# A change to a kernel

A Trainium2 kernel in raw Bass. Each change is traced through the code before it is run; then its result is given, and at the end why.

## The inputs

From the reference program:

~~~python
D_MODEL = 1024
BATCH = 1
SEQ = 256
DEPTH = 2
GRID_W = 64
CTX_LEN = 256
QBLK = 128
EPS = 1e-6
NEG_INF = -1e30
ROPE_DIM = 64
ROPE_BASE = 10000.0
N_MOD = 9
FFN_DIM = 2816
FFN_RES = 0.5
N_BRANCH = 3
DIFF_D = 64
DIFF_HEADS = D_MODEL // (2 * DIFF_D)
DIFF_V = 2 * DIFF_D
WIN_HEAD_DIM = 64
WIN_Q_HEADS = D_MODEL // WIN_HEAD_DIM
WIN_KV_HEADS = WIN_Q_HEADS // 4
WIN_GROUP = WIN_Q_HEADS // WIN_KV_HEADS
WINDOW = 128
WIN_SCALE = WIN_HEAD_DIM ** -0.5
MLA_HEADS = D_MODEL // 128
MLA_Q_RANK = 384
MLA_KV_RANK = 256
MLA_NOPE = 128
MLA_ROPE = ROPE_DIM
MLA_V = 128
MLA_SCALE = (MLA_NOPE + MLA_ROPE) ** -0.5
MIX_SPLITS = (
    DIFF_HEADS * 2 * DIFF_D,
    DIFF_HEADS * 2 * DIFF_D,
    DIFF_HEADS * DIFF_V,
    WIN_Q_HEADS * WIN_HEAD_DIM,
    WIN_KV_HEADS * WIN_HEAD_DIM,
    WIN_KV_HEADS * WIN_HEAD_DIM,
    MLA_Q_RANK,
    MLA_KV_RANK,
    MLA_ROPE,
    N_BRANCH * D_MODEL,
)
MIX_IN = sum(MIX_SPLITS)
_drawn_inputs = setup_inputs
def setup_inputs(seed: int = 0) -> dict:
    key = jax.random.key(seed)
    ks = jax.random.split(key, 19)
    nrm = lambda k, shape, scale: scale * jax.random.normal(k, shape, jnp.float32)
    return {
        'x': nrm(ks[0], (BATCH, SEQ, D_MODEL), 1.0),
        'c': nrm(ks[1], (BATCH, D_MODEL), 1.0),
        'ctx': nrm(ks[2], (BATCH, CTX_LEN, D_MODEL), 1.0),
        'c_ctx': nrm(ks[3], (D_MODEL,), 1.0),
        'ada_w': nrm(ks[4], (DEPTH, D_MODEL, N_MOD * D_MODEL), 0.3 * D_MODEL ** -0.5),
        'ada_b': nrm(ks[5], (DEPTH, N_MOD * D_MODEL), 0.02),
        'norm_g': 1.0 + nrm(ks[6], (DEPTH, 6, D_MODEL), 0.02),
        'ffn_w_in': nrm(ks[7], (DEPTH, 2, D_MODEL, 2 * FFN_DIM), D_MODEL ** -0.5),
        'ffn_w_out': nrm(ks[8], (DEPTH, 2, FFN_DIM, D_MODEL), FFN_DIM ** -0.5),
        'mix_w_in': nrm(ks[9], (DEPTH, D_MODEL, MIX_IN), D_MODEL ** -0.5),
        'diff_lambda': nrm(ks[10], (DEPTH, 4, DIFF_D), 0.1),
        'diff_subln_g': 1.0 + nrm(ks[11], (DEPTH, DIFF_V), 0.02),
        'win_sink': nrm(ks[12], (DEPTH, WIN_Q_HEADS), 0.5),
        'mla_q_norm_g': 1.0 + nrm(ks[13], (DEPTH, MLA_Q_RANK), 0.02),
        'mla_kv_norm_g': 1.0 + nrm(ks[14], (DEPTH, MLA_KV_RANK), 0.02),
        'mla_w_uq': nrm(ks[15], (DEPTH, MLA_Q_RANK, MLA_HEADS * (MLA_NOPE + MLA_ROPE)), MLA_Q_RANK ** -0.5),
        'mla_w_ukv': nrm(ks[16], (DEPTH, MLA_KV_RANK, MLA_HEADS * (MLA_NOPE + MLA_V)), MLA_KV_RANK ** -0.5),
        'branch_w': nrm(ks[17], (DEPTH, N_BRANCH, D_MODEL, D_MODEL), D_MODEL ** -0.5),
        'mix_w_out': nrm(ks[18], (DEPTH, D_MODEL, D_MODEL), D_MODEL ** -0.5),
    }
def setup_inputs(seed=0):
    import zlib
    import numpy as np
    out = dict(_drawn_inputs(seed))
    spreads = {}
    factors = {'norm_g': 5.389,
     'diff_lambda': 5.383,
     'diff_subln_g': 8.0,
     'win_sink': 8.0,
     'mla_q_norm_g': 8.0,
     'mla_kv_norm_g': 8.0}
    for name, (base, spread) in spreads.items():
        noise = np.random.default_rng([zlib.crc32(name.encode()), seed]).standard_normal(out[name].shape)
        drawn = base * np.exp(spread * noise) if base else spread * noise
        out[name] = jnp.asarray(drawn.astype(out[name].dtype))
    for name, factor in factors.items():
        out[name] = (out[name] * factor).astype(out[name].dtype)
    return out
~~~

## The kernel

This version passes the check below. Parts that the changes do not touch are left out, as marked.

~~~python
from contextlib import ExitStack
import numpy as np
import concourse.bass as bass
from concourse import mybir
F32 = mybir.dt.float32
F32R = mybir.dt.float32r
ALU = mybir.AluOpType
ACT = mybir.ActivationFunctionType
AX_X = mybir.AxisListType.X
P = 128
D = 1024
KC = D // P
S = 256
T = 512
LAYERS = 2
# ... lines 16 to 20 left out
EPS = 1e-6
NEG = -1e30
WINDOW = 128
Q_RANK, KV_RANK = 384, 256
QC, KVC = Q_RANK // P, KV_RANK // P
# ... lines 26 to 33 left out
STAT, ADA_BANK = 5, 6
# ... lines 35 to 41 left out
        self.c, self.step, self.i = c, step, i
# ... lines 43 to 58 left out
def wait(eng, sem, value):
    if isinstance(value, int) and value <= 0:
        return
    eng.wait_ge(sem, value)
# ... lines 63 to 66 left out
        self.kind, self.layer, self.src, self.tokens, self.first = kind, layer, src, tokens, first
        self.iters, self.groups, self.tiles, self.adds = iters, groups, tiles, dict(adds or {})
        self.sub, self.post, self.pre, self.vectors = sub, post, pre, vectors
        self.per_tile, self.dst, self.cols, self.x, self.kpg = per_tile, dst, cols, x, kpg
        self.mode, self.blocks, self.nq, self.r = mode, blocks, nq, r
        self.peel_first = self.peel_last = False
def make_plan():
    plan = []
    def add(kind, layer, **kw):
# ... lines 76 to 90 left out
    for layer in range(LAYERS):
        last = layer == LAYERS - 1
        nq = S if last else T
        def ffn(sub, tokens):
            made = vectors[(layer, sub)]
# ... lines 96 to 137 left out
    at = {}
    g = n = 0
    for ph in plan:
        ph.g, ph.n, ph.at = g, n, dict(at)
# ... lines 142 to 156 left out
    next(ph for ph in products if ph.kind == "rope").peel_first = True
    products[-1].peel_last = True
    return plan, g
def build(nc, io, silu_rows, out):
    plan, all_groups = make_plan()
    lambda_init = [0.8 - 0.6 * float(np.exp(-0.3 * l)) for l in range(LAYERS)]
    with ExitStack() as ctx:
# ... lines 164 to 178 left out
        inv = sb("inv", [P, T])
        tmp = sb("tmp", [P, 2, T])
        acc = sb("acc", [P, T])
# ... lines 182 to 185 left out
        subg = sb("subg", [P, LAYERS])
        lat_g = sb("lat_g", [P, LAYERS, QC + KVC])
# ... lines 188 to 203 left out
        def at(name, shape, offset, dt=F32):
            assert offset + int(np.prod(shape[1:])) * 4 <= arena_bytes, name
            return nc.alloc_sbuf_tensor_at(name, shape, dt, offset=arena_at + offset)
        KB = 1024
        shift_w = at("shift_w", [P, KC, D], 0)
        scale_w = at("scale_w", [P, KC, D], 32 * KB)
        ghi = at("ghi", [P, FC, T], 0, F32R)
        glo = at("glo", [P, FC, T], FC * T * 4, F32R)
        qk = at("qk", [P, 16, T], 0)
        q = qk[:, 0:8, :]
        k = qk[:, 8:16, :]
        yhi = at("yhi", [P, 8, T], 0, F32R)
        v = at("v", [P, 4, D], 32 * KB)
        ylo = at("ylo", [P, 8, T], 48 * KB, F32R)
        lat = at("lat", [P, QC + KVC, T], 78 * KB)
        lhi = at("lhi", [P, QC + KVC, T], 48 * KB, F32R)
# ... lines 220 to 225 stand in the diff
            return ctx.enter_context(nc.semaphore(name))
        raw_loaded = [sem(f"raw_loaded{s}") for s in range(RAW)]
        shift_w_loaded = [sem(f"shift_w_loaded{s}") for s in range(KC // ADA_PAIR)]
        scale_w_loaded = [sem(f"scale_w_loaded{s}") for s in range(KC // ADA_PAIR)]
        ada_loaded = [sem(f"ada_loaded{s}") for s in range(ADA_RING)]
        x_loaded = sem("x_loaded")
        c_loaded = sem("c_loaded")
        consts_loaded = sem("consts_loaded")
        consts_made = sem("consts_made")
        silu_c = sem("silu_c")
        silu_rows_made = sem("silu_rows_made")
        silu_rows_stored = sem("silu_rows_stored")
        c_all_loaded = sem("c_all_loaded")
        c_spread = sem("c_spread")
        hi_ready = sem("hi_ready")
        lo_ready = sem("lo_ready")
        group_used = sem("group_used")
        bank_free = [sem(f"bank_free{b}") for b in range(BANKS)]
        first_shift = sem("first_shift")
        ada_dot = sem("ada_dot")
# ... lines 246 to 258 stand in the diff
            first = 1 if ph.peel_first else 0
            last = 1 if ph.peel_last else 0
            if ph.iters == 1 or ph.groups % RAW:
                for i in range(ph.iters):
                    body(i)
# ... lines 264 to 274 left out
        def base(ph, name):
            return ph.at.get(name, 0)
# ... lines 277 to 321 left out
        def rope_dst(ph, i, j, cols):
            if ph.dst == "kr":
                return kr[:, cols]
            t = {"q": q, "k": k, "qk": qk, "qr": qr}[ph.dst]
# ... lines 326 to 332 left out
        mods_flat = mods[:, :, :, :, :].rearrange("p l m c s -> p (l m c s)")
        ada_b_flat = ada_b[:, :, :, :, :].rearrange("p l m c s -> p (l m c s)")
        def scale_or_gate(eng, l, m):
            sub, part = divmod(m, 3)
            g = norm_g[:, l, 2 * sub + part - 1, :, :]
# ... lines 338 to 343 stand in the diff
            return 0 if qt < S // P else S // P
        def turns(ph):
            return 1 if ph.mode == "a" else 2
        def turned(ph, u, n):
            if ph.mode == "a":
                return tmp[:, u % 2, :]
            return (acc, inv)[n][:, :] if u % 2 else tmp[:, n, :]
        def outputs(ph, b):
            if ph.mode == "b":
                return [(b, ps[:, 6 + b % 2, 0:ph.nq])]
            return [(2 * b + n, ps[:, 6 + n, 0:ph.nq]) for n in range(2)]
        def act_attention(act, ph, inverse):
            units, nq = ph.units, ph.nq
            scale = MLA_SCALE if ph.mode == "c" else HEAD_SCALE
            def exp(u):
                e, nk = u % 2, T - keys(units[u][1]) * P
                act.wait_ge(done["bias"], base(ph, "bias") + u + 1)
                wait(act, done["turned"], base(ph, "turned") + u - 1 if u >= 2 else 0)
                if ph.mode == "b":
                    act.activation(se[:, e, :], sd[:, e, :], ACT.Exp)
                for n in range(2):
                    last = act.activation(prob[:, e, n, 0:nk], ps[:, 2 * e + n, 0:nk], ACT.Exp,
                                          bias=nb[:, e, n:n + 1], scale=scale, accum_out=sm[:, e, n:n + 1])
                last.then_inc(done["exp"], 1)
            def turned_copy(u):
                nk = T - keys(units[u][1]) * P
                act.wait_ge(done["turned"], base(ph, "turned") + u + 1)
                wait(act, done["pv"], base(ph, "pv") + u - 1 if u >= 2 else 0)
                for n in range(turns(ph)):
                    last = act.activation(turned(ph, u, n)[:, 0:nk], ps[:, 4 + n, 0:nk], ACT.Copy)
# ... lines 374 to 376 left out
            for s in range(len(units) + 4):
                for b in range(ph.blocks):
                    if ph.mode == "a" and s == last_unit(ph, b) + 4:
                        act.wait_ge(done["ynorm"], base(ph, "ynorm") + b + 1)
                        act.activation(yhi[:, b, 0:nq], acc[:, 0:nq], ACT.Copy).then_inc(done["yhi"], 1)
                    if ph.mode != "a" and s == last_unit(ph, b) + 2:
                        act.wait_ge(done["pv"], base(ph, "pv") + last_unit(ph, b) + 1)
                        for c, src in outputs(ph, b):
                            last = act.activation(yhi[:, c, 0:nq], src, ACT.Copy)
                        last.then_inc(done["yhi"], 1)
                if s < len(units):
                    turned_copy(s)
                for b in range(ph.blocks):
                    if ph.mode == "a" and s == last_unit(ph, b) + 2:
                        act.wait_ge(done["pv"], base(ph, "pv") + last_unit(ph, b) + 1)
                        wait(act, done["ylo"], base(ph, "ylo") + b)
                        act.activation(acc[:, 0:nq], ps[:, 6 + b % 2, 0:nq], ACT.Square).then_inc(done["asq"], 1)
# ... lines 394 to 397 left out
        def dve_attention(dve, ph, step):
            units, nq, l = ph.units, ph.nq, ph.layer
            scale = MLA_SCALE if ph.mode == "c" else HEAD_SCALE
            def biases(u):
# ... lines 402 to 404 left out
                step(dve.tensor_reduce(mx[:, e, :], ps[:, 2 * e:2 * e + 2, 0:nk], AX_X, ALU.max, negate=True))
                if ph.mode == "b":
                    negs = nsink[:, l, 2 * b:2 * b + 2]
                    step(dve.scalar_tensor_tensor(nb[:, e, :], mx[:, e, :], scale, negs, ALU.mult, ALU.min))
                    dve.tensor_tensor(sd[:, e, :], sink[:, l, 2 * b:2 * b + 2], nb[:, e, :], ALU.add)\
                       .then_inc(done["bias"], 1)
                else:
                    dve.tensor_scalar(nb[:, e, :], mx[:, e, :], scale, None, ALU.mult).then_inc(done["bias"], 1)
            def normalize(u):
                e, nk = u % 2, T - keys(units[u][1]) * P
                dve.wait_ge(done["exp"], base(ph, "exp") + u + 1)
                if ph.mode == "b":
                    step(dve.tensor_tensor(sm[:, e, :], sm[:, e, :], se[:, e, :], ALU.add))
                step(dve.reciprocal(rc[:, e, :], sm[:, e, :]))
                p0, p1 = prob[:, e, 0, 0:nk], prob[:, e, 1, 0:nk]
                if ph.mode == "a":
                    step(dve.tensor_scalar(p1, p1, rc[:, e, 1:2], lam[:, l:l + 1], ALU.mult, ALU.mult))
                    dve.scalar_tensor_tensor(p0, p0, rc[:, e, 0:1], p1, ALU.mult, ALU.subtract)\
                       .then_inc(done["prob"], 1)
                else:
                    dve.tensor_scalar(p0, p0, rc[:, e, 0:1], None, ALU.mult)
                    dve.tensor_scalar(p1, p1, rc[:, e, 1:2], None, ALU.mult).then_inc(done["prob"], 1)
# ... lines 427 to 429 left out
            for s in range(len(units) + 4):
                for b in range(ph.blocks):
                    if ph.mode != "a" and s == last_unit(ph, b) + 2:
                        dve.wait_ge(done["yhi"], base(ph, "yhi") + b + 1)
                        for c, src in outputs(ph, b):
                            last = dve.tensor_tensor(ylo[:, c, 0:nq], src, yhi[:, c, 0:nq].bitcast(F32),
                                                     ALU.subtract)
# ... lines 437 to 455 stand in the diff
                e, kc = u % 2, keys(units[u][1])
                nk = T - kc * P
                cols, ks = slice(qt * P, (qt + 1) * P), slice(kc * P, T)
                wait(pe, done["exp"], base(ph, "exp") + u - 1 if u >= 2 else 0)
                for n in range(2):
                    o = ps[:, 2 * e + n, 0:nk]
                    half = slice(64 * n, 64 * n + 64)
                    if ph.mode == "c":
                        pe.matmul(o, q[:, 2 * b + n, cols], k[:, 2 * b + n, ks], start=True, stop=False)
                        last = pe.matmul(o, qr[half, b, cols], kr[half, ks], start=False, stop=True)
                    else:
                        kb = b if ph.mode == "a" else b // 4
                        masked = ph.mode == "b" and kc == 0
                        last = pe.matmul(o, q[half, b, cols], k[half, kb, ks], start=True, stop=not masked)
                        if masked:
                            other = (1 - qt) * P
                            last = pe.matmul(ps[:, 2 * e + n, other:other + P], ident[:, :], mask[:, qt, :],
                                             start=False, stop=True)
                last.then_inc(done["score"], 1)
            def turn(u):
                e, nk = u % 2, T - keys(units[u][1]) * P
                pe.wait_ge(done["prob"], base(ph, "prob") + u + 1)
                wait(pe, done["pt"], base(ph, "pt") + u if u else 0)
                for n in range(turns(ph)):
                    for c in range(nk // P):
                        cs = slice(c * P, (c + 1) * P)
                        last = pe.transpose(ps[:, 4 + n, cs], prob[:, e, n, cs], ident[:, :])
                last.then_inc(done["turned"], 1)
            def weighted(u):
# ... lines 485 to 487 left out
                if qt == 0:
                    if ph.mode == "a":
                        wait(pe, done["ynorm"], base(ph, "ynorm") + b - 1 if b >= 2 else base(ph, "ynorm"))
                        wait(pe, done["ylo"], base(ph, "ylo") if b < 2 else 0)
                    else:
                        before = b if ph.mode == "c" else b - 1
                        wait(pe, done["ylo"], base(ph, "ylo") + before if before > 0 else base(ph, "ylo"))
                for n in range(turns(ph)):
                    to = 6 + (n if ph.mode == "c" else b % 2)
                    rows = slice(64 * n, 64 * n + 64) if ph.mode == "b" else slice(0, P)
                    first = {"a": b, "b": b // 4, "c": 2 * b + n}[ph.mode] * P + rows.start
                    vs = slice(first, first + rows.stop - rows.start)
                    for kc in range(kc0, T // P):
                        last = pe.matmul(ps[rows, to, qt * P:(qt + 1) * P], v[:, kc, vs],
# ... lines 502 to 506 left out
            for s in range(len(units) + 3):
                if s < len(units):
                    turn(s)
                if s + 2 < len(units):
                    scores(s + 2)
                if 1 <= s <= len(units):
                    weighted(s - 1)
# ... lines 514 to 520 stand in the diff
            for b in range(ph.blocks):
                pool.wait_ge(done["yhi"], base(ph, "yhi") + b + 1)
                pool.tensor_tensor(ylo[:, b, 0:ph.nq], acc[:, 0:ph.nq], yhi[:, b, 0:ph.nq].bitcast(F32),
                                   ALU.subtract).then_inc(done["ylo"], 1)
        @block.sync
        def _(sp):
            sp.dma_start(cvec[:, :, :], io["cvec"]).then_inc(c_loaded, 16)
            sp.dma_start(c_all[:, :], io["c_rows"].to_broadcast([P, 2 * D])).then_inc(c_all_loaded, 16)
# ... lines 529 to 533 left out
            small = [(ada_b, "ada_b"), (norm_g, "norm_g"), (dlam, "dlam"), (subg, "subg"), (lat_g, "lat_g"),
                     (cos, "cos"), (sin, "sin"), (ident, "ident"), (mask, "mask")]
            for dst, name in small:
                sp.dma_start(dst[tuple([slice(None)] * len(dst.shape))], io[name]).then_inc(consts_loaded, 16)
# ... lines 538 to 544 left out
            def group_loads(ph, i):
                for j in range(ph.groups):
                    g = Idx(ph.g + j, ph.groups, i)
                    wait(sp, lo_ready, g.val(1 - RAW))
# ... lines 549 to 553 left out
            for c in range(KC):
                name, count = residual(plan[-1], c)
                sp.wait_ge(done[name], count)
# ... lines 557 to 559 left out
        def _(pool):
            def add_square(n, number, tokens):
                pool.wait_ge(done["sq"], n.val(1))
                wait(pool, done["acc"], n.val())
                pool.tensor_tensor(acc[:, 0:tokens], acc[:, 0:tokens], tmp[:, number, 0:tokens], ALU.add)\
                    .then_inc(done["acc"], 1)
# ... lines 566 to 571 left out
            def feed_modulation_vectors(ph):
                pool.wait_ge(done["xlo"], base(ph, "xlo"))
                pool.wait_ge(silu_rows_stored, 16)
                pool.dma_start(c_all[:, :], silu_rows.to_broadcast([P, 2 * D])).then_inc(c_spread, 16)
# ... lines 576 to 588 left out
            for ph in plan:
                if ph.vectors:
                    feed_modulation_vectors(ph)
                if ph.kind == "norm" and ph.post:
                    for n, c in enumerate(POOL_CHUNKS):
                        pool.wait_ge(done["gated"], base(ph, "gated") + c + 1)
                        pool.tensor_tensor(x[:, c, 0:ph.tokens], x[:, c, 0:ph.tokens], work[:, c, 0:ph.tokens],
                                           ALU.add).then_inc(done["xp"], 1)
                if ph.kind == "y":
                    pool.wait_ge(done["stat"], base(ph, "stat"))
                    if "ylo" in ph.at:
                        pool.wait_ge(done["ylo"], base(ph, "ylo"))
                    pool.memset(acc[:, :], 0.0).then_inc(acc_zero, 1)
# ... lines 602 to 607 left out
                if ph.kind == "attn" and ph.mode == "a":
                    pool_attention(pool, ph)
                if ph.kind == "rope":
                    def body(i, ph=ph):
                        for j in range(ph.tiles):
# ... lines 613 to 615 left out
                            wait(pool, done["rope"], r.val(-1))
                            pool.tensor_tensor(acc[:, r.ring(2) * S:(r.ring(2) + 1) * S],
                                               tmp[:, r.ring(2), 0:S], cos[:, :], ALU.mult).then_inc(rope_mul, 1)
# ... lines 619 to 622 left out
        def _(act):
            steps = 0
# ... lines 625 to 629 left out
            def split_hi(g):
                if isinstance(g.i, int) and g.val() >= all_groups:
                    return
                act.wait_ge(raw_loaded[g.ring(RAW)], g.lap(RAW, 1) * 16)
                wait(act, group_used, g.val(1 - SPLIT))
                act.activation(whi[:, g.ring(SPLIT), :], raw[:, g.ring(RAW), :], ACT.Copy).then_inc(hi_ready, 1)
            def inverse(dst, bank, tokens, width, stat, name="stat"):
# ... lines 637 to 645 stand in the diff
                act.activation(tmp[:, number, 0:tokens], src, ACT.Square).then_inc(done["sq"], 1)
            use_table(SILU)
            act.wait_ge(c_loaded, 16)
            act.activation(cvec[:, :, :], cvec[:, :, :], ACT.Silu).then_inc(silu_c, 1)
            act.wait_ge(c_all_loaded, 16)
# ... lines 651 to 653 left out
            for ph in plan:
                tk = ph.tokens
                if ph.kind == "norm":
                    if ph.post:
                        inverse(inv[:, 0:tk], STAT, tk, D, base(ph, "stat") + 1)
                    if ph.pre:
                        for c in range(KC):
                            if ph.post:
                                name, count = residual(ph, c)
                                act.wait_ge(done[name], count)
                            elif c == 0:
                                act.wait_ge(x_loaded, 16)
                            if c < 2:
                                wait(act, done["acc"], base(ph, "acc"))
                            else:
                                act.wait_ge(done["xsum"], base(ph, "xsum") + c - 1)
                            act.activation(tmp[:, c % 2, 0:tk], x[:, c, 0:tk], ACT.Square)\
                               .then_inc(done["xsq"], 1)
                        if not ph.post:
                            split_hi(Idx(0, 0, 0))
                        inverse(inv[:, 0:tk], STAT, tk, D, base(ph, "xsum") + KC, "xsum")
                        l, sub = ph.pre
                        for c in range(KC):
                            act.wait_ge(done["scaled"], base(ph, "scaled") + c + 1)
                            for s in streams(tk):
# ... lines 679 to 681 left out
                    if not ph.post:
# ... lines 683 to 702 left out
                elif ph.kind == "y":
                    use_table(LN_EXP)
                    if ph.src == "ffn_out":
                        act.wait_ge(done["glo"], base(ph, "glo"))
                        act.wait_ge(done["made"], base(ph, "made"))
# ... lines 708 to 723 left out
                elif ph.kind == "rope":
                    for b in range(BANKS):
                        act.wait_ge(bank_free[b], tiles_before(ph, b))
                    wait(act, done["m"], base(ph, "m"))
                    def body(i, ph=ph, tk=tk):
                        for j in range(ph.tiles):
# ... lines 730 to 733 left out
                            wait(act, done["rope"], r.val(-1))
# ... lines 735 to 740 left out
                elif ph.kind == "plain":
                    i = 0
                    for j in range(ph.tiles):
# ... lines 744 to 746 left out
                        dst = {"lat": lat, "qn": q, "kn": k}[ph.dst]
                        act.activation(dst[:, j, 0:tk], ps[:, n.ring(BANKS), 0:tk], ACT.Copy)\
                           .then_inc(bank_free[n.ring(BANKS)], 1)
                elif ph.kind == "v":
                    def body(i, ph=ph):
                        for j in range(ph.groups):
                            split_hi(Idx(ph.g + j + 1, ph.groups, i))
                        for t in range(ph.tiles):
# ... lines 755 to 757 left out
                            dst = v[:, t, col:col + ph.cols] if isinstance(i, int) else \
# ... lines 759 to 762 left out
                elif ph.kind == "merge":
                    use_table(SIGMOID)
                    def body(i, ph=ph, tk=tk):
                        for j in range(2):
# ... lines 767 to 771 left out
                            before = gate.plus(-1)
                            if j or not (isinstance(i, int) and i == 0):
                                act.wait_ge(bank_free[before.ring(BANKS)], before.lap(BANKS, 1))
# ... lines 775 to 777 left out
                elif ph.kind == "msplit":
                    for c in range(KC):
# ... lines 780 to 782 left out
                        act.activation(yhi[:, c, 0:tk], work[:, c, 0:tk], ACT.Copy).then_inc(done["mhi"], 1)
                elif ph.kind == "latnorm":
                    use_table(LN_EXP)
                    for c in range(QC + KVC):
                        if c == 0:
                            act.wait_ge(done["rope"], base(ph, "rope"))
                        if c >= 2:
                            act.wait_ge(done["stat"], base(ph, "stat") + c - 1)
                        act.activation(tmp[:, c % 2, :], lat[:, c, :], ACT.Square).then_inc(done["lsq"], 1)
# ... lines 792 to 800 left out
        def _(dve):
            steps = 0
# ... lines 803 to 808 left out
            def step(ins):
                nonlocal steps
                ins.then_inc(dve_step, 1)
                steps += 1
                dve.wait_ge(dve_step, steps)
# ... lines 814 to 829 left out
            def ada_block(block):
# ... lines 831 to 833 left out
                for s in range(2):
                    dot = Idx(2 * block.c + s, 2 * block.step, block.i)
                    wait(dve, ada_dot, dot.val(-1))
                    to = dot.val(2 * FIRST_ADA * KC)
                    to = mods_flat[:, to:to + 1] if isinstance(to, int) else mods_flat[:, bass.ds(to, 1)]
                    dve.scalar_tensor_tensor(products[:, s, :], ada[:, slot, :], 1.0, c_all[:, s * D:(s + 1) * D],
                                             ALU.mult, ALU.mult, accum_out=to).then_inc(ada_dot, 1)
# ... lines 841 to 849 left out
            def finish_vectors(ph):
# ... lines 851 to 854 left out
                step(dve.tensor_tensor(mods_flat[:, span], mods_flat[:, span], ada_b_flat[:, span], ALU.add))
                for l, m in ph.vectors:
                    if m % 3:
                        scale_or_gate(dve, l, m).then_inc(done["made"], 1)
            dve.memset(ones[:, :], 1.0).then_inc(consts_made, 1)
            dve.memset(eps[:, :], EPS).then_inc(consts_made, 1)
            first_modulations()
            for l in range(LAYERS):
                for n in range(2):
                    dve.tensor_tensor(dprod[:, l, n:n + 1], dlam[:, l, 2 * n:2 * n + 1],
                                      dlam[:, l, 2 * n + 1:2 * n + 2], ALU.mult).then_inc(consts_made, 1)
            for l in range(LAYERS):
                step(dve.tensor_scalar(subg[:, l:l + 1], subg[:, l:l + 1], 1.0 - lambda_init[l], None, ALU.mult))
            step(dve.tensor_scalar(nsink[:, :, :], sink[:, :, :], -1.0, None, ALU.mult))
            for ph in plan:
                tk = ph.tokens
# ... lines 871 to 877 stand in the diff
                               .then_inc(done["gated"], 1)
                        gated(0)
                        for c in range(KC):
                            if c + 1 < KC:
                                gated(c + 1)
                            if c not in POOL_CHUNKS:
                                dve.wait_ge(done["gated"], base(ph, "gated") + c + 1)
                                dve.tensor_tensor(x[:, c, 0:tk], x[:, c, 0:tk], work[:, c, 0:tk], ALU.add)\
                                   .then_inc(done["x"], 1)
                    if ph.pre:
# ... lines 888 to 894 stand in the diff
                            for s in streams(tk):
                                last = dve.scalar_tensor_tensor(
                                    work[:, c, sl(s)], x[:, c, sl(s)], mods[:, l, 3 * sub + 1, c, s:s + 1],
                                    inv[:, sl(s)], ALU.mult, ALU.mult)
                            last.then_inc(done["scaled"], 1)
                        scaled(0)
                        for c in range(KC):
# ... lines 902 to 904 left out
                            for s in streams(tk):
                                last = dve.scalar_tensor_tensor(
                                    xlo[:, c, sl(s)], work[:, c, sl(s)], mods[:, l, 3 * sub, c, s:s + 1],
                                    xhi[:, c, sl(s)].bitcast(F32), ALU.add, ALU.subtract)
                            last.then_inc(done["xlo"], 1)
                    if not ph.post:
                        dve.wait_ge(lam_exp, 1)
                        for l in range(LAYERS):
                            step(dve.scalar_tensor_tensor(lam[:, l:l + 1], elam[:, l, 0:1], lambda_init[l],
                                                          elam[:, l, 1:2], ALU.add, ALU.subtract))
                elif ph.kind == "ffn_in":
                    def body(i, count, first, ph=ph, tk=tk):
                        for j in range(2):
# ... lines 918 to 924 left out
                            dve.tensor_tensor(tmp[:, 1, 0:tk], tmp[:, 0, 0:tk], ps[:, b.ring(BANKS), 0:tk],
                                              ALU.mult).then_inc(bank_free[b.ring(BANKS)], 1)
                            for n in range(count // 2):
                                ada_block(Idx(first + j * count // 2 + n, count, i))
                            dve.wait_ge(done["ghi"], p.val(1))
                            c = Idx(j, 2, i)
                            dve.tensor_tensor(chunk(glo, c, tk), tmp[:, 1, 0:tk], chunk(ghi, c, tk).bitcast(F32),
# ... lines 932 to 935 left out
                    while start < ph.iters:
# ... lines 937 to 939 left out
                        count = counts[start]
# ... lines 941 to 953 left out
                elif ph.kind == "rope":
                    start = steps
                    def body(i, ph=ph, start=start):
                        for j in range(ph.tiles):
# ... lines 958 to 966 left out
                            dve.tensor_tensor(b, b, sin[:, :], ALU.mult).then_inc(dve_step, 1)
                            dve.wait_ge(dve_step, st.val(2))
                            dve.wait_ge(rope_mul, r.val(1))
                            dve.tensor_tensor(rope_dst(ph, i, j, slice(0, S)),
                                              acc[:, r.ring(2) * S:(r.ring(2) + 1) * S], b, ALU.add)\
# ... lines 972 to 974 left out
                    steps += 2 * ph.tiles * ph.iters
# ... lines 976 to 983 left out
                elif ph.kind == "merge":
                    def body(i, ph=ph, tk=tk):
                        for j in range(2):
# ... lines 987 to 993 left out
                            dst = chunk(work, c, tk) if ph.r == 0 else tmp[:, 1, 0:tk]
                            dve.tensor_tensor(dst, tmp[:, 0, 0:tk], ps[:, b.ring(BANKS), 0:tk], ALU.mult)\
                               .then_inc(bank_free[b.ring(BANKS)], 1)
                            if ph.r:
                                dve.wait_ge(bank_free[b.ring(BANKS)], b.lap(BANKS, 1))
                                dve.tensor_tensor(chunk(work, c, tk), chunk(work, c, tk), tmp[:, 1, 0:tk], ALU.add)\
                                   .then_inc(done["m"], 1)
                    run(dve, ph, body)
                elif ph.kind == "msplit":
                    for c in range(KC):
                        dve.wait_ge(done["mhi"], base(ph, "mhi") + c + 1)
# ... lines 1005 to 1011 stand in the diff
                           .then_inc(done["lt"], 1)
                    normed(0)
                    for c in range(QC + KVC):
                        if c + 1 < QC + KVC:
                            normed(c + 1)
# ... lines 1017 to 1019 left out
                elif ph.kind == "attn":
                    dve_attention(dve, ph, step)
        @block.tensor
        def _(pe):
            def shift_products():
                pe.wait_ge(silu_c, 1)
                for block in range(KC):
                    if block % ADA_PAIR == 0:
                        pe.wait_ge(shift_w_loaded[block // ADA_PAIR], 16)
                    for c in range(KC):
                        last = pe.matmul(ps[:, ADA_BANK, 2 * block:2 * block + 2],
                                         shift_w[:, block, c * P:(c + 1) * P], cvec[:, c, :],
# ... lines 1032 to 1038 stand in the diff
            def group_pieces(ph, j):
                if ph.src == "ffn_out":
                    tile, part = divmod(j, 3)
                    n = KC if part < 2 else FC - 2 * KC
                    return [(tile, KC * part + c, c * P, part == 0 and c == 0, part == 2 and c == n - 1)
                            for c in range(n)]
                per, depth = ph.tiles // ph.groups, {"uq": QC, "uk": KVC}.get(ph.src, KC)
                return [(per * j + t, c, (t * depth + c) * P, c == 0, c == depth - 1)
                        for t in range(per) for c in range(depth)]
            def moving(ph, tile):
                tk, j = ph.tokens, tile
                if ph.kind == "merge" and j % 2:
                    return yhi, ylo, 0, "ylo", None
                if ph.src == "ffn_out":
                    return ghi, glo, 0, "glo", FC
                if ph.src == "wo":
                    return yhi, ylo, 0, "mlo", KC
                if ph.src == "uq":
                    return lhi, llo, 0, "llo", QC + KVC
                if ph.src == "uk":
                    return lhi, llo, QC, "llo", QC + KVC
                return xhi, xlo, 0, "xlo", KC
            def group_products(ph, i, j):
# ... lines 1062 to 1064 left out
                tk = ph.tokens
                for tile, c, col, start, stop in pieces:
                    hi, lo, first, ready, chunks = moving(ph, tile)
                    n = bank(ph, i, tile)
                    if start:
                        wait(pe, bank_free[n.ring(BANKS)], n.lap(BANKS))
# ... lines 1071 to 1075 left out
                    o = ps[:, n.ring(BANKS), 0:tk]
                    w = whi[:, s, col:col + P]
                    pe.matmul(o, w, hi[:, first + c, 0:tk], start=start, stop=False)
                    pe.matmul(o, w, lo[:, first + c, 0:tk], start=False, stop=False)
                pe.wait_ge(lo_ready, g.val(1))
                for tile, c, col, start, stop in pieces:
                    hi, lo, first, _, _ = moving(ph, tile)
                    n = bank(ph, i, tile)
                    last = pe.matmul(ps[:, n.ring(BANKS), 0:tk], wlo[:, s, col:col + P], hi[:, first + c, 0:tk],
                                     start=False, stop=stop)
                last.then_inc(group_used, 1)
            def token_products(ph, i, j):
                g = Idx(ph.g + j, ph.groups, i)
                s = g.ring(SPLIT)
                hi, lo, first = (lhi, llo, QC) if ph.x == "lat" else (xhi, xlo, 0)
                pe.wait_ge(hi_ready, g.val(1))
                for low in range(2):
                    if low:
                        pe.wait_ge(lo_ready, g.val(1))
                    for t in range(T // P):
                        n = bank(ph, i, t)
                        if j == 0 and not low:
                            wait(pe, bank_free[n.ring(BANKS)], n.lap(BANKS))
                        o = ps[:, n.ring(BANKS), 0:ph.cols]
# ... lines 1100 to 1111 left out
            for ph in plan:
                if ph.kind == "norm":
                    if ph.post:
                        pe.wait_ge(done["acc"], base(ph, "acc"))
                        stat(ph, 0)
# ... lines 1117 to 1136 stand in the diff
                                  start=c in (0, QC), stop=c in (QC - 1, QC + KVC - 1)).then_inc(done["stat"], 1)
                elif ph.kind == "attn":
                    pe_attention(pe, ph)
                elif ph.iters:
                    wait(pe, done["exp"], base(ph, "exp"))
# ... lines 1142 to 1160 left out
def layout(x, c, ctx, c_ctx, ada_w, ada_b, norm_g, ffn_w_in, ffn_w_out, mix_w_in, diff_lambda, diff_subln_g,
# ... lines 1162 to 1167 left out
    a["shift_w"] = blocked(ada_w[0][:, :D]).reshape(-1, ADA_PAIR, P, D).transpose(0, 2, 1, 3)
    a["scale_w"] = ada_w[0][:, D:2 * D].T.reshape(-1, ADA_PAIR, P, D).transpose(0, 2, 1, 3)
    a["ada_rows"] = ada_w.transpose(0, 2, 1).reshape(-1, P, D)[FIRST_ADA * KC:]
    a["ada_b"] = np.repeat(ada_b.reshape(L, N_MOD, KC, P).transpose(3, 0, 1, 2)[..., None], 2, -1)
    a["norm_g"] = np.repeat(norm_g.reshape(L, 6, KC, P).transpose(3, 0, 1, 2)[..., None], 2, -1)
    ab = blocked(ffn_w_in).reshape(L, 2, 2, FC, P, D).transpose(0, 1, 3, 2, 4, 5)
    a["ffn_in"] = ab.reshape(L, 2, 2 * FC, P, D)
# ... lines 1175 to 1228 left out
~~~

## The check

Each version is built for the chip and then run in the instruction-level simulator with its race detector on. The run must end, and the outputs must be finite and agree with the reference within bounds. A version can fail by a data race, a semaphore race, a deadlock, NaN or inf, wrong values, a read of memory that it has not written, or a refusal by the build. The simulator fills memory that was never written with NaN and refuses most reads of bytes that still belong to an earlier tile.

## Change 1, to the kernel above

~~~diff
--- before.py
+++ after.py
@@ -220,6 +220,7 @@
         llo = at("llo", [P, QC + KVC, T], 58 * KB, F32R)
         qr = at("qr", [P, 4, T], 68 * KB)
         kr = at("kr", [P, T], 76 * KB)
+        sub_v = at("sub_v", [P, T], 68 * KB)
         prob = at("prob", [P, 2, 2, T], 78 * KB)
         ps = ctx.enter_context(nc.psum_tensor("ps", [P, 8, 512], F32))
         def sem(name):
@@ -246,13 +247,12 @@
         done = {name: sem(f"{name}_done") for name in (
             "ghi", "glo", "gated", "xp", "xsq", "xsum", "sq", "acc", "stat", "inv", "x", "scaled", "xhi", "xlo", "rope", "m", "mhi",
             "mlo", "lsq", "lt", "lhi", "llo", "score", "bias", "exp", "prob", "turned", "pt", "pv",
-            "yhi", "ylo", "asq", "ynorm", "made")}
+            "yhi", "ylo", "asq", "ynorm", "ln", "refined", "made")}
         rope_mul = sem("rope_mul")
         acc_zero = sem("acc_zero")
         lam_sum = sem("lam_sum")
         lam_exp = sem("lam_exp")
         dve_step = sem("dve_step")
-        act_step = sem("act_step")
         stored = sem("stored")
         block = ctx.enter_context(nc.Block())
         def run(eng, ph, body):
@@ -338,6 +338,15 @@
             factor, op = (1.0, ALU.add) if part == 1 else (1.0 if sub == 1 else 0.5, ALU.mult)
             dst = mods[:, l, m, :, :]
             return eng.scalar_tensor_tensor(dst, dst, factor, g, op, ALU.mult)
+        def newton_start(dve, ln, bank_, tokens, width, v):
+            dve.wait_ge(done["ln"], ln)
+            dve.tensor_scalar(v, ps[:, bank_, 0:tokens], 1.0 / width, EPS, ALU.mult, ALU.add)\
+               .then_inc(done["refined"], 1)
+        def newton_residue(step, dve, dst, v):
+            step(dve.tensor_tensor(v, v, dst, ALU.mult))
+            step(dve.scalar_tensor_tensor(v, v, -0.5, dst, ALU.mult, ALU.mult))
+        def newton_end(step, dve, dst, v):
+            step(dve.scalar_tensor_tensor(dst, v, 1.5, dst, ALU.add, ALU.mult))
         def last_unit(ph, b):
             return (b + 1) * ph.per_block - 1
         def keys(qt):
@@ -437,19 +446,25 @@
                         last.then_inc(done["ylo"], 1)
                 if s + 1 < len(units):
                     normalize(s + 1)
+                ended = [b for b in range(ph.blocks) if ph.mode == "a" and s == last_unit(ph, b) + 3]
+                dst, var = inv[:, 0:nq], sub_v[:, 0:nq]
+                for b in ended:
+                    newton_start(dve, base(ph, "inv") + b + 1, STAT, nq, P, var)
+                    dve.wait_ge(done["refined"], base(ph, "inv") + b + 1)
+                    dve.wait_ge(done["inv"], base(ph, "inv") + b + 1)
+                    newton_residue(step, dve, dst, var)
                 if s + 2 < len(units):
                     biases(s + 2)
-                for b in range(ph.blocks):
-                    if ph.mode == "a" and s == last_unit(ph, b) + 3:
-                        dve.wait_ge(done["inv"], base(ph, "inv") + b + 1)
-                        dve.scalar_tensor_tensor(acc[:, 0:nq], ps[:, 6 + b % 2, 0:nq], subg[:, l:l + 1],
-                                                 inv[:, 0:nq], ALU.mult, ALU.mult).then_inc(done["ynorm"], 1)
+                for b in ended:
+                    newton_end(step, dve, dst, var)
+                    dve.scalar_tensor_tensor(acc[:, 0:nq], ps[:, 6 + b % 2, 0:nq], subg[:, l:l + 1],
+                                             inv[:, 0:nq], ALU.mult, ALU.mult).then_inc(done["ynorm"], 1)
         def pe_attention(pe, ph):
             units = ph.units
             for b in range(BANKS):
                 pe.wait_ge(bank_free[b], tiles_before(ph, b))
             pe.wait_ge(done["rope"], base(ph, "rope"))
-            wait(pe, done["inv"], base(ph, "inv"))
+            wait(pe, done["refined"], base(ph, "inv"))
             wait(pe, done["pt"], base(ph, "pt"))
             def scores(u):
                 b, qt = units[u]
@@ -514,7 +529,7 @@
                 for b in range(ph.blocks):
                     if ph.mode == "a" and s == last_unit(ph, b) + 2:
                         pe.wait_ge(done["asq"], base(ph, "asq") + b + 1)
-                        wait(pe, done["inv"], base(ph, "inv") + b)
+                        wait(pe, done["refined"], base(ph, "inv") + b)
                         pe.matmul(ps[:, STAT, 0:ph.nq], ones[:, :], acc[:, 0:ph.nq], start=True, stop=True)\
                           .then_inc(done["stat"], 1)
         def pool_attention(pool, ph):
@@ -637,9 +652,9 @@
                 nonlocal steps
                 act.wait_ge(done[name], stat)
                 act.activation(dst, ps[:, bank, 0:tokens], ACT.Ln, bias=eps[:, 0:1], scale=1.0 / width)\
-                   .then_inc(act_step, 1)
+                   .then_inc(done["ln"], 1)
                 steps += 1
-                act.wait_ge(act_step, steps)
+                act.wait_ge(done["ln"], steps)
                 act.activation(dst, dst, ACT.Exp, scale=-0.5).then_inc(done["inv"], 1)
             def square(src, number, tokens, n):
                 wait(act, done["acc"], n.val(-1))
@@ -871,7 +886,11 @@
                 if ph.kind == "norm":
                     if ph.post:
                         l, sub = ph.post
+                        newton_start(dve, base(ph, "inv") + 1, STAT, tk, D, tmp[:, 0, 0:tk])
+                        dve.wait_ge(done["refined"], base(ph, "inv") + 1)
                         dve.wait_ge(done["inv"], base(ph, "inv") + 1)
+                        newton_residue(step, dve, inv[:, 0:tk], tmp[:, 0, 0:tk])
+                        newton_end(step, dve, inv[:, 0:tk], tmp[:, 0, 0:tk])
                         dve.wait_ge(done["made"], base(ph, "made"))
                         def gated(c):
                             dve.tensor_tensor(work[:, c, 0:tk], work[:, c, 0:tk], inv[:, 0:tk], ALU.mult)\
@@ -888,7 +907,12 @@
                         l, sub = ph.pre
                         if not ph.post:
                             split_lo(Idx(0, 0, 0))
-                        dve.wait_ge(done["inv"], base(ph, "inv") + (2 if ph.post else 1))
+                        count = base(ph, "inv") + (2 if ph.post else 1)
+                        newton_start(dve, count, STAT, tk, D, tmp[:, 0, 0:tk])
+                        dve.wait_ge(done["refined"], count)
+                        dve.wait_ge(done["inv"], count)
+                        newton_residue(step, dve, inv[:, 0:tk], tmp[:, 0, 0:tk])
+                        newton_end(step, dve, inv[:, 0:tk], tmp[:, 0, 0:tk])
                         for c in POOL_CHUNKS if ph.post else ():
                             dve.wait_ge(done["xp"], residual(ph, c)[1])
                         def scaled(c):
@@ -1005,7 +1029,15 @@
                         dve.tensor_tensor(ylo[:, c, 0:tk], work[:, c, 0:tk], yhi[:, c, 0:tk].bitcast(F32),
                                           ALU.subtract).then_inc(done["mlo"], 1)
                 elif ph.kind == "latnorm":
-                    dve.wait_ge(done["inv"], base(ph, "inv") + 2)
+                    dve.wait_ge(done["stat"], base(ph, "stat") + QC + KVC)
+                    count = base(ph, "inv") + 1
+                    rms = [(inv[:, :], tmp[:, 0, :], 4, Q_RANK), (acc[:, :], tmp[:, 1, :], 5, KV_RANK)]
+                    for n, (dst, var, bank_, width) in enumerate(rms):
+                        newton_start(dve, count + n, bank_, T, width, var)
+                        dve.wait_ge(done["refined"], count + n)
+                        dve.wait_ge(done["inv"], count + n)
+                        newton_residue(step, dve, dst, var)
+                        newton_end(step, dve, dst, var)
                     def normed(c):
                         dve.scalar_tensor_tensor(lat[:, c, :], lat[:, c, :], lat_g[:, ph.layer, c:c + 1],
                                                  (inv if c < QC else acc)[:, :], ALU.mult, ALU.mult)\
@@ -1032,7 +1064,7 @@
                                          start=c == 0, stop=c == KC - 1)
                 last.then_inc(first_shift, 1)
             def stat(ph, before):
-                wait(pe, done["inv"], base(ph, "inv") + before)
+                wait(pe, done["refined"], base(ph, "inv") + before)
                 wait(pe, done["pt"], base(ph, "pt"))
                 pe.matmul(ps[:, STAT, 0:ph.tokens], ones[:, :], acc[:, 0:ph.tokens], start=True, stop=True)\
                   .then_inc(done["stat"], 1)
@@ -1117,20 +1149,20 @@
                     else:
                         shift_products()
                     if ph.pre:
-                        wait(pe, done["inv"], base(ph, "inv") + (1 if ph.post else 0))
+                        wait(pe, done["refined"], base(ph, "inv") + (1 if ph.post else 0))
                         for c in range(KC):
                             pe.wait_ge(done["xsq"], base(ph, "xsq") + c + 1)
                             pe.matmul(ps[:, STAT, 0:ph.tokens], ones[:, :], tmp[:, c % 2, 0:ph.tokens],
                                       start=c == 0, stop=c == KC - 1).then_inc(done["xsum"], 1)
                     if not ph.post:
                         pe.wait_ge(consts_made, 2 + 2 * LAYERS)
-                        pe.wait_ge(done["inv"], 1)
+                        pe.wait_ge(done["refined"], 1)
                         pe.matmul(ps[:, STAT, 0:2 * LAYERS], ones[0:64, :],
                                   dprod[:, :, :].rearrange("p l n -> p (l n)"), start=True, stop=True)\
                           .then_inc(lam_sum, 1)
                 elif ph.kind == "latnorm":
                     wait(pe, done["pt"], base(ph, "pt"))
-                    wait(pe, done["inv"], base(ph, "inv"))
+                    wait(pe, done["refined"], base(ph, "inv"))
                     for c in range(QC + KVC):
                         pe.wait_ge(done["lsq"], base(ph, "lsq") + c + 1)
                         pe.matmul(ps[:, 4 if c < QC else 5, :], ones[:, :], tmp[:, c % 2, :],
~~~

### Trace

1. Hunks in order.
- `sub_v = at("sub_v", [P, T], 68 * KB)`: a 2 KB arena view.
- Semaphores: `ln` and `refined` join `done`; `act_step` goes.
- Helpers `newton_start`, `newton_residue`, `newton_end`: DVE reads one PSUM bank and updates `v` and `dst`.
- `dve_attention`: the inverse wait moves in front of `biases(s + 2)`; Newton on `inv` and `sub_v`, bank STAT = 5.
- `pe_attention`, entry and loop: waits on `inv` become waits on `refined`.
- `inverse` on ACT: Ln increments `ln`, and the self-wait follows it.
- Norm, post and pre: Newton on `inv` with `tmp[:, 0]`.
- `latnorm` on DVE: a wait on `stat`, then Newton on `inv`/`tmp[:, 0]`/bank 4 and `acc`/`tmp[:, 1]`/bank 5.
- PE `stat`, norm pre, lambda matmul, `latnorm`: waits on `refined`.

2. Arithmetic. Take v = sum/width + EPS and r = exp(-0.5 ln v). `newton_residue` makes v·r, then (v·r·-0.5)·r. `newton_end` makes (that + 1.5)·r, which is r(1.5 - 0.5·v·r²). This is the right Newton step, so values should become slightly more exact. The widths passed, D, P, Q_RANK and KV_RANK, fit the groups that are summed.

3. Legality. `dve.tensor_scalar(v, ps[:, bank_, 0:tokens], 1.0 / width, EPS, ...)` has one PSUM input and an SBUF fp32 output. The other operations have two SBUF inputs that start at partition 0, so the different-quadrant hazard does not arise. In place with equal addresses is a form the kernel already uses, for example on `work`.

4. Do the counts agree? `ln` rises once per call of `inverse`, just before `inv`, so after n calls both are n, and `base(ph, "inv") + 1` is a valid `ln` target. In ACT, `steps` counts the same calls in `inverse`. `refined` rises once per `newton_start`: post 1, pre 1, latnorm 2, mode a one per block. First norm: base 0, count 1; DVE waits `ln` 1, and `refined` becomes 1. PE's lambda matmul waits `refined` 1 before writing STAT. The calls of `inverse` for mode a and latnorm are left out, but the old waits (`inv` + b + 1, `inv` + 2) fix their number. Each of `ln` and `refined` has one incrementing engine, so no foreign increment can satisfy a wait.

5. Bank 5 hazards. Could PE overwrite STAT under the new DVE read? `refined` is attached to that read, which itself follows Ln through `ln`. PE's `refined` waits therefore cover both readers; dropping `inv` loses nothing, since Exp reads only SBUF. ACT and DVE are not in the bank together, because DVE waits for Ln to complete.

6. Same-engine hazards. The PSUM read writes `v`, and `dve.wait_ge(done["refined"], count)` comes before `newton_residue`. Every later operation goes through `step`, which waits for completion. The Trainium skill says the DVE pipeline drain does not protect a read after a write; here semaphores do. `dst` is touched only after `done["inv"]`, that is after Exp. Closed.

7. `tmp[:, 0]` in norm post. Earlier users are the y phase's ACT squares and the Pool additions. PE's matmul waits `done["acc"]` at the base, so all Pool reads are over before `stat`, Ln and DVE. The next writer is ACT's `tmp[:, c % 2, ...]` at c = 0, which waits on the residual of chunk 0. That comes from `gated`, after `newton_end` has completed. Closed.

8. `tmp[:, 0]` in norm pre. Ln waits `xsum` + KC, so PE has finished all eight reads of `tmp`. Later ACT writers of `tmp` need products of `xlo`, which DVE makes after Newton. Is `inv` overwritten while `gated` still reads it? The second Ln waits for xsum of all eight chunks, hence all residuals, hence all gated chunks.

9. Latnorm. Five squares alternate in `tmp[:, 0..1]`; PE increments `stat` for each. The new `done["stat"]` + 5 wait puts both scratch halves after their last PE read; without it, tmp[:, 1] or tmp[:, 0] might still be in use when bank 4 is ready. Trip 0: DVE reads bank 4 after `ln` base + 1, while ACT may read bank 5; different banks. Trip 1: bank 5 after base + 2. The next writer of bank 4 is mode c's `turn`, behind the products that need `llo`, and DVE makes that after both reads. The line with the `ready` wait in `group_products` is left out.

10. `sub_v` bytes: 68–70 KB, inside `qr` (68–76) and `glo` (44–88). Clear of `llo` (ends 68), `ylo` (ends 64), `kr` (76) and `prob` (78). `glo` is read by ffn_out, which ends before mode a. Does mode a hold live `qr`? Only mode c reads it, and it is rotated from the latent queries. `lat` shares 78 KB with `prob`, so latents cannot survive mode a; `qr` must be written later, in `rope`. The plan's order is left out, but this overlap pins it. `newton_start` writes `sub_v` before its first read.

11. Deadlock question in mode a: DVE now waits for `inv` at s = L + 3 before `biases(s + 2)`. Take two query tiles per block, block 0: L = 1, s = 4. DVE needs stat(0): PE trip 3, after turn(3), scores(5), weighted(2). turn(3) needs prob(3), made by normalize in DVE trip 2. scores(5) needs exp(3), whose bias comes from DVE trip 1. weighted(2) starts block 1, whose waits are only the bases. asq(0) is in ACT trip 3. None needs DVE trip 4.

12. General trip, block b, s = 2b + 4. asq(b) waits ylo of block b - 1, whose yhi is in ACT trip 2b + 3, earlier in the same trip, and needs ynorm(b - 1) from DVE trip 2b + 2. weighted(2b + 2) needs ynorm(b - 1), the same trip. Last block, b = 7: s = 18, within `len(units) + 4` = 20 trips, and no further biases remain. With four tiles per block the distances grow.

13. One place decides: where ACT calls `inverse`, in lines 394 to 397. If it stood in trip L + 3 after exp(L + 5), it would wait for biases(L + 5), which DVE now issues after the inverse: a cycle. In trip L + 2, beside asq, only biases(L + 4) matters, from DVE trip L + 2, and no cycle forms. The four unseen lines must also hold the `exp` call; a separate loop with its own condition would be tight there, but the trip and the order are not printed.

14. Reuse in mode a. Ln of block b + 1 overwrites `inv` only after asq(b + 1), which waits ylo(b), after ynorm(b) has read `inv`. `sub_v` is DVE's alone. At entry to modes b and c, bank 5 is a turn bank; `wait(pe, done["refined"], base(ph, "inv"))` covers the last block's read.

15. Weighing. No printed line shows a race, a wrong value or an illegal operand. The remaining doubt is the ACT order of step 13. The riskiest new access is DVE's second reading of STAT, closed by `wait(pe, done["refined"], base(ph, "inv") + b)`. The forecast is a pass.

Verdict before the run: it passes the check (chance of passing: 86 in 100).

### Result

The version passed the check.

## Why change 1 passed

A near version failed with a data race:

~~~text
RaceCondition: Single-core race (core 0)
WRITE(tmp) without proper synchronization with prior op READ(tmp) which is PE instruction #4239, but this WRITE is only synchronized with PE instructions through #4237.
Prior Instruction I-13271 :  PE Matmult wait:S[lsq_done]>=5 out=[dt.float32@ps_set+2560:[[4096, 128], [1, 512]]] in=[dt.float32@tmp_set:[[1024, 128], [1, 512]], dt.float32@ones_set:[[128, 128], [1, 128]]] start_tensor_calc=False stop_tensor_calc=True tile_size=(128, 128) tile_position=(0, 0)  update:S[stat_done]++1
[cut]
~~~

From that version to this one:

~~~diff
--- before.py
+++ after.py
@@ -457,7 +457,7 @@
                     biases(s + 2)
                 for b in ended:
-                        newton_end(step, dve, dst, var)
-                        dve.scalar_tensor_tensor(acc[:, 0:nq], ps[:, 6 + b % 2, 0:nq], subg[:, l:l + 1],
-                                                 inv[:, 0:nq], ALU.mult, ALU.mult).then_inc(done["ynorm"], 1)
+                    newton_end(step, dve, dst, var)
+                    dve.scalar_tensor_tensor(acc[:, 0:nq], ps[:, 6 + b % 2, 0:nq], subg[:, l:l + 1],
+                                             inv[:, 0:nq], ALU.mult, ALU.mult).then_inc(done["ynorm"], 1)
         def pe_attention(pe, ph):
             units = ph.units
@@ -1030,4 +1030,5 @@
                                           ALU.subtract).then_inc(done["mlo"], 1)
                 elif ph.kind == "latnorm":
+                    dve.wait_ge(done["stat"], base(ph, "stat") + QC + KVC)
                     count = base(ph, "inv") + 1
                     rms = [(inv[:, :], tmp[:, 0, :], 4, Q_RANK), (acc[:, :], tmp[:, 1, :], 5, KV_RANK)]
~~~

The place most likely to break is `latnorm`, where Newton borrows `tmp[:, 0, :]` and `tmp[:, 1, :]`, the halves that PE still reads as squares. Five squares alternate there: c = 0, 2, 4 use half 0. Bank 4 takes c = 0 to 2 and bank 5 takes c = 3 and 4. The inverse for bank 4 can therefore be ready before c = 4 has been multiplied.

`dve.wait_ge(done["stat"], base(ph, "stat") + QC + KVC)` closes this: each matmul increments `stat`, so all five reads have ended before the first `newton_start` writes.

The near version lacks that line; its other difference is indentation that leaves the same statements in the same loop. Its message names a PE Matmult with `lsq_done` >= 5 and output `ps_set+2560`, which is bank 5 (5 × 512): the c = 4 matmul, #4239. The DVE write is ordered only through #4237, which by consecutive numbering is c = 2, the last product into bank 4. The racing write is likely `newton_start` for n = 0 into `tmp[:, 0, :]`; the message does not name it. The latnorm calls of `inverse` on ACT, with the `stat` counts they pass, are left out; the printed wait before ACT's square of c = 4, `base(ph, "stat") + c - 1`, also asks for just three products, that is through c = 2.

The deciding rule comes from code and message: a wait on `ln` covers only the PE reads that preceded that Ln.

On a chip. No chip run of this version is shown, and a pass in the simulator leaves that open.

The trace in hindsight. The forecast was right. Step 9 decided it: it named the `done["stat"]` + 5 wait and said that without it the `tmp` scratch might still be in use when bank 4 is ready, which is the near version's race. The step 15 choice of STAT as the riskiest access was less apt, though its closing line holds. The result settles step 13 for the simulator: the unseen ACT order forms no cycle with the Newton wait placed before `biases(s + 2)`. It also bears out the step 10 inference that no live `qr` is lost to `sub_v`.

To carry over. When a change borrows as scratch a ring buffer that another engine reads, check that the wait before the first write covers the last read of that ring, not merely the reads behind the value being refined.
